# A change to a kernel

A Trainium2 kernel in raw Bass. Each change is traced through the code before it is run; then its result is given, and at the end why.

## The inputs

From the reference program:

~~~python
D_MODEL = 1024
BATCH = 1
SEQ = 256
DEPTH = 2
EPS = 1e-6
ROPE_THETA = 10000.0
D_FF = 2816
GDN_HEADS = 4
GDN_DK = 128
GDN_DV = 128
GDN_CONV = 4
GDN_CHUNK = 64
RET_HEADS = 4
RET_DK = 64
RET_DV = 128
RET_CHUNK = 64
DIL_HEADS = 4
DIL_DH = 128
DIL_PATTERNS = ((128, 1), (512, 4), (2048, 16))
DIFF_HEADS = 4
DIFF_DK = 64
DIFF_DV = 128
Q_BLOCK = 128
GDN_QK_W = GDN_HEADS * GDN_DK
GDN_V_W = GDN_HEADS * GDN_DV
GDN_CONV_W = 2 * GDN_QK_W + GDN_V_W
RET_QK_W = RET_HEADS * RET_DK
RET_V_W = RET_HEADS * RET_DV
IN0_SPLITS = (GDN_CONV_W, GDN_V_W, GDN_HEADS, GDN_HEADS, RET_QK_W, RET_QK_W, RET_V_W, RET_V_W)
IN0_W = sum(IN0_SPLITS)
MIX0_W = GDN_V_W + RET_V_W
DIL_W = DIL_HEADS * DIL_DH
DIFF_QK_W = DIFF_HEADS * 2 * DIFF_DK
DIFF_V_W = DIFF_HEADS * DIFF_DV
IN1_SPLITS = (DIL_W, DIL_W, DIL_W, DIFF_QK_W, DIFF_QK_W, DIFF_V_W)
IN1_W = sum(IN1_SPLITS)
MIX1_W = DIL_W + DIFF_V_W
N_EVEN = (DEPTH + 1) // 2
N_ODD = DEPTH // 2
MIX_WIDTH = 1024
A_GROUPS = 4
CHUNK = 128
def setup_inputs(seed=0):
    out = dict(first_inputs(seed))
    for name, value in second_inputs(seed + 1).items():
        if name != "x":
            out[name + "_2"] = value
    return out
def setup_inputs(seed=0):
    import zlib
    import numpy as np
    out = dict(_drawn_inputs(seed))
    spreads = {}
    factors = {'l1_lambda_k1': 8.271,
     'l1_lambda_k2': 7.46,
     'sgu_ln_b_2': 3.824,
     'rwkv_w2_2': 3.825,
     'nsa_cmp_pos_k_2': 8.0,
     'moe_router_b_2': 4.307,
     'l0_ffn2_norm': 2.779,
     'l1_ffn2_norm': 2.936,
     'rwkv_k_k_2': 2.763,
     'rwkv_gn_b_2': 3.156,
     'nsa_cmp_pos_v_2': 2.91,
     'l1_ffn1_norm': 4.294,
     'l1_mix_norm': 3.362,
     'l1_diff_norm': 3.317}
    for name, (base, spread) in spreads.items():
        noise = np.random.default_rng([zlib.crc32(name.encode()), seed]).standard_normal(out[name].shape)
        drawn = base * np.exp(spread * noise) if base else spread * noise
        out[name] = jnp.asarray(drawn.astype(out[name].dtype))
    for name, factor in factors.items():
        out[name] = (out[name] * factor).astype(out[name].dtype)
    return out
~~~

## The kernel

This version passes the check below. Parts that the changes do not touch are left out, as marked.

~~~python
import math
from contextlib import ExitStack
import numpy as np
import concourse.bass as bass
from concourse import mybir
F32 = mybir.dt.float32
F32R = mybir.dt.float32r
BF16 = mybir.dt.bfloat16
ACT = mybir.ActivationFunctionType
ALU = mybir.AluOpType
AX = mybir.AxisListType
P = 128
SEQ, D_MODEL, D_FF = 256, 1024, 2816
TT = SEQ // P
KT = D_MODEL // P
# ... lines 16 to 18 left out
COLS = STEP // KT
SLOTS = 3
PART = STEP // 3
TURN = 6
HEADS = 4
LEVELS = 7
LAMBDA_INIT = 0.8 - 0.6 * math.exp(-0.3)
CMP_N, CMP_PAD = 15, 16
NETWORK = [("ffn", 0), ("delta", 1), ("ffn", 2), ("ffn", 3), ("attention", 4), ("ffn", 5), ("final", 0),
           ("rwkv", 6), ("ffn", 7), ("sparse", 8), ("moe", 9), ("final", 1)]
FF_STEPS, EXPERT_STEPS = D_FF // P, D_EXPERT // P
OUT_STEPS = -(-D_MODEL // COLS)
DELTA_T, DELTA_K = 4, 6
ATT_K = 8
RWKV_K, RWKV_T = 3, 5
SPARSE_K, SPARSE_T, SPARSE_C = 3, 6, 3
STEPS = {"ffn": FF_STEPS, "moe": EXPERTS * EXPERT_STEPS + 1, "final": 0, "delta": DELTA_T + DELTA_K + OUT_STEPS,
# ... lines 36 to 39 left out
        self.at, self.width = {}, 0
# ... lines 41 to 72 left out
def network_kernel(nc, x_in, stream, columns_in, rows_in, tables_in, gains_in, out, marks):
    ctx = ExitStack()
    with ctx:
        def sb(name, shape):
            return ctx.enter_context(nc.sbuf_tensor(name, shape, F32))
        def sem(name):
            return ctx.enter_context(nc.semaphore(name))
        ring = sb("ring", [P, SLOTS, STEP])
        X = sb("X", [P, TT, D_MODEL])
        hT_hi, hT_lo = (ctx.enter_context(nc.sbuf_tensor(n, [P, KT, SEQ], F32R)) for n in ("hT_hi", "hT_lo"))
        O = sb("O", [P, TT, D_MODEL])
# ... lines 84 to 92 left out
        warm, warm_exp, warm_silu = (sb(n, [P, 1]) for n in ("warm", "warm_exp", "warm_silu"))
        psum = ctx.enter_context(nc.psum_tensor("psum", [P, 8, 512], F32))
        class Arena:
# ... lines 96 to 100 left out
            def __call__(self, name, shape, dtype=F32):
                self.taken += 4 * math.prod(shape[1:])
                return self.own.enter_context(nc.sbuf_tensor(name, shape, dtype))
# ... lines 104 to 107 left out
        with Arena() as take:
            w_hi, w_lo = (take(n, [P, 2, STEP], F32R) for n in ("w_hi", "w_lo"))
            silu, gated = (take(n, [P, 2, SEQ]) for n in ("silu", "gated"))
# ... lines 111 to 115 left out
        def col(name):
            return columns[:, COLUMN[name]]
        def row(name):
            return rows[:, ROW[name]]
        def table(name):
            return tables[:, TABLE[name]]
# ... lines 122 to 125 left out
        ident, ones = table("ident"), table("ones")
# ... lines 127 to 132 left out
        lo_last_ready = sem("lo_last_ready")
# ... lines 134 to 152 left out
        rwkv, sparse, moe, proj, inverse = (stages[n] for n in ("rwkv", "sparse", "moe", "proj", "inverse"))
        def after(label):
            name, n = marks.get(label, ("norm_tensor", 1))
            return progress[name].sem, n
        bank_of, bank_order = {}, []
        def open_bank(pe, label):
            n = len(bank_order)
            bank_of[label] = n % 8
            bank_order.append(label)
            if n >= 8 and bank_order[n - 8] is not None:
                pe.wait_ge(*after(f"used {bank_order[n - 8]}"))
            return psum[:, n % 8, :]
# ... lines 165 to 170 left out
        def skip_banks(position):
            while len(bank_order) % 8 != position:
                bank_order.append(bank_order[len(bank_order) - 8])
        def bank(label):
            return psum[:, bank_of[label], :]
        first_step, total = [], 0
# ... lines 177 to 179 left out
        moe_first = total - sum(STEPS[kind] for kind, _ in NETWORK if kind == "moe")
# ... lines 181 to 184 left out
        def split_hi(act, g, gv, parts=range(3), freed=None):
# ... lines 186 to 195 left out
        def split_lo(dve, g, gv, parts=range(2)):
            k = in_ring(g, g)[0]
            for i in parts:
                dve.wait_ge(hi_ready, 2 * gv + i + 1)
                dve.tensor_tensor(part(w_lo, g, i), ring[:, k, i * PART:(i + 1) * PART], part(w_hi, g, i).bitcast(F32), ALU.subtract) \
                   .then_inc(lo_ready, 1)
        def split_lo_last(pool, g, gv):
            k = in_ring(g, g)[0]
            pool.wait_ge(hi_last_ready, gv + 1)
            pool.tensor_tensor(part(w_lo, g, 2), ring[:, k, 2 * PART:STEP], part(w_hi, g, 2).bitcast(F32), ALU.subtract) \
                .then_inc(lo_last_ready, 1)
# ... lines 207 to 217 left out
        def keep_warm(pe, bank_, n):
            for _ in range(n):
                pe.matmul(bank_.rearrange("p (o c) -> p o c", o=2), idle_w, idle_x, start=True, stop=True, skip_group_check=True)
# ... lines 221 to 284 left out
        def head_vector(dve, n, pairs=PAIRS):
            hi, lo = operand(n)
            for p in pairs:
                dve.wait_ge(*after(f"norm {n} hi {p}"))
# ... lines 289 to 293 left out
        def stats_scalar(act, n):
# ... lines 295 to 300 left out
            act.activation(rms[:, :], squares[:, :], ACT.Sqrt, bias=eps).then_inc(*norm.scalar(f"norm {n} root"))
            if NETWORK[n][0] == "ffn":
                act.activation(warm[:, :], eps, ACT.Silu)
        def stats_vector(dve, n, factor=None):
            dve.wait_ge(*after(f"norm {n} root"))
            dve.reciprocal(rstd[:, :], rms[:, :]).then_inc(*norm.vector(f"norm {n} rstd"))
            dve.wait_ge(*norm.vector.so_far())
            for t in range(TT):
                dve.tensor_scalar(rstd_diag[:, t, :], ident, rstd[:, t:t + 1], None, ALU.mult).then_inc(*norm.vector(f"norm {n} diag"))
# ... lines 310 to 320 left out
        def turn_tensor(pe, name, stage, tiles, sources, ts=range(TT), warm=(0, 0)):
            for t in ts:
                for q in range(0, tiles, 4):
# ... lines 324 to 329 left out
                    last.then_inc(*stage.tensor(f"{name} turn {t} {q}"))
        def turned(t, q):
            return (slice(None), slice(q, q + 4), slice(t * P, (t + 1) * P)), four(O[:, t, q * P:(q + 4) * P])
        def places(tiles, ts):
            return [(t, q) for t in ts for q in range(0, tiles, 4)]
        def turn_vector(dve, name, stage, tiles, ts=range(TT)):
            for t, q in places(tiles, ts):
                dve.wait_ge(*after(f"{name} hi {t} {q}"))
                at, _ = turned(t, q)
                dve.tensor_tensor(hT_lo[at], four(bank(f"{name} turn {t} {q}")), hT_hi[at].bitcast(F32), ALU.subtract) \
                   .then_inc(*stage.vector(f"{name} hT {t} {q}"))
                marks[f"used {name} turn {t} {q}"] = marks[f"{name} hT {t} {q}"]
        def turn_scalar(act, name, stage, tiles, ts=range(TT)):
            for t, q in places(tiles, ts):
                act.wait_ge(*after(f"{name} turn {t} {q}"))
                act.activation(hT_hi[turned(t, q)[0]], four(bank(f"{name} turn {t} {q}")), ACT.Copy).then_inc(*stage.scalar(f"{name} hi {t} {q}"))
        def wait_hT(eng, name, t=TT - 1, k=KT - 1):
            eng.wait_ge(*after(f"{name} hT {t} {k - k % 4}"))
        def four(ap):
            return ap.rearrange("p (m c) -> p m c", m=4)
# ... lines 350 to 361 left out
        def proj_tensor(pe, name, g0, kinds, source, tiles=KT, between={}, after_first=None, warm=0, after_tile={}, keep_last=False):
# ... lines 363 to 397 left out
        def proj_copies_scalar(act, name, at, kinds, place, between={}, ahead=False, later={}):
            g0 = first_step[at]
            act.wait_ge(*after(f"norm {at} rstd"))
            for n, (s, kind, j) in enumerate(proj_tiles(kinds)):
# ... lines 402 to 407 left out
                if owner(n, kind) == 0:
                    act.wait_ge(*after(f"{name} {s} {j}"))
                    (dst, src), = place(s, j, bank(f"{name} {s} {j}"))
                    act.activation(dst, src, ACT.Copy, scale=rstd[:, j:j + 1]).then_inc(*proj.scalar(f"used {name} {s} {j}"))
        def proj_copies_vector(dve, name, at, kinds, place, between={}, ahead=False, later={}, lasts=()):
            g0, row_kept = first_step[at], False
            for n, (s, kind, j) in enumerate(proj_tiles(kinds)):
# ... lines 415 to 420 left out
                if s in lasts and j == 0 and s + 1 < len(kinds) + ahead:
                    dve.wait_ge(lo_last_ready, g0 + s + 1)
# ... lines 423 to 431 left out
                places_ = place(s, j, bank(f"{name} {s} {j}"))
                scales = place(s, j, rstd_row) if kind != "k" else places_
                for i, ((dst, src), (_, scale)) in enumerate(zip(places_, scales)):
                    if kind == "k":
                        ins = dve.tensor_scalar(dst, src, rstd[:, j:j + 1], None, ALU.mult)
# ... lines 437 to 444 stand in the diff
            for mine in range(2):
                for _, s, j in [x for x in tiles if x[0] == mine][-1:]:
                    eng.wait_ge(*after(f"used {name} {s} {j}"))
        def out_tensor(pe, name, at, tiles=KT, after_first=None, warm=0, turns=2):
            g0, into_ffn = first_step[at] + STEPS[NETWORK[at][0]] - OUT_STEPS, NETWORK[at + 1][0] == "ffn"
            if into_ffn:
                skip_banks(0 if after_first is None else 8 - turns)
            heads = {(1, 0): lambda: head_tensor(pe, at + 1, (0,)), (2, 0): lambda: head_tensor(pe, at + 1, (1, 2))}
            routes = {(1, 0): lambda: route_turn_tensor(pe, at + 1, 0), (1, 1): lambda: router_tensor(pe, range(0, 2), True),
# ... lines 454 to 476 stand in the diff
                split_hi(act, g0 + OUT_STEPS, g0 + OUT_STEPS, freed=f"{name} out {OUT_STEPS - 2} {TT - 1}")
                head_scalar(act, at + 1, (1, 2))
                split_hi(act, g0 + OUT_STEPS + 1, g0 + OUT_STEPS + 1, (0, 1), freed=f"{name} out {OUT_STEPS - 1} {TT - 1}")
        def out_pool(pool, at, first=0):
            g0 = first_step[at] + STEPS[NETWORK[at][0]] - OUT_STEPS
            if NETWORK[at + 1][0] == "moe":
                route_pool(pool, at + 1)
# ... lines 484 to 496 stand in the diff
                dve.tensor_tensor(X[:, j, c0:c1], X[:, j, c0:c1], bank(f"{name} out {s} {j}")[:, 0:c1 - c0], ALU.add) \
                   .then_inc(*proj.vector(f"used {name} out {s} {j}"))
                for k in range(KT):
# ... lines 500 to 514 left out
        def out_turn_vector(dve, name, at, stage, tiles=KT, meanwhile=None):
# ... lines 516 to 530 left out
        def ffn_loop(eng, n, step):
            turns = (n - 2) // TURN
# ... lines 533 to 537 left out
        def ffn_tensor(pe, at):
# ... lines 539 to 566 left out
            def down(s, sv, first, last):
                g = g0 + s
                pe.wait_ge(lo_last_ready, g0 + sv + 1)
# ... lines 570 to 600 left out
        def ffn_scalar(act, at):
            n, g0, f0 = STEPS[NETWORK[at][0]], first_step[at], ffn_steps_before[at]
            def step(s, sv):
# ... lines 604 to 606 left out
                act.activation(up_sums[:, s % 2, :, :], up_half(s, 1), ACT.Copy).then_inc(ffn_extra_kept, 1)
# ... lines 608 to 622 left out
        def ffn_vector(dve, at, factor):
            n, g0, f0 = STEPS[NETWORK[at][0]], first_step[at], ffn_steps_before[at]
            def step(s, sv):
# ... lines 626 to 638 left out
                dve.tensor_tensor(gated[:, s % 2, :], silu[:, s % 2, :], sums[:, 1, :], ALU.mult).then_inc(ffn_gated, 1)
                dve.wait_ge(ffn_gated, 2 * (f0 + sv) + 1)
                dve.tensor_copy(act_hi[:, s % 2, :], gated[:, s % 2, :]).then_inc(ffn_gated, 1)
# ... lines 642 to 670 left out
        def inverse_vector(dve, name, A, T, U, AM, meanwhile=None, begun=False, at_level={}, ahead={}):
# ... lines 672 to 695 left out
        def inverse_scalar(act, name, U, Y, meanwhile=None, at_level={}):
# ... lines 697 to 710 left out
        def inverse_pool(pool, name, A, AM, at_level={}):
# ... lines 712 to 719 left out
        def inverse_tensor(pe, name, T, U, Y, AM, warm=0, meanwhile=None, at_level={}):
# ... lines 721 to 801 left out
        def delta_tensor(pe, at):
# ... lines 803 to 892 left out
            gated = [f"delta gated {t}" for t in range(TT)]
# ... lines 894 to 896 left out
        def delta_scalar(act, at):
            def does(label, *args, **kw):
                act.activation(*args, **kw).then_inc(*delta.scalar(label))
            def activate(s):
                mine = slice(3 * s, 3 * s + 3)
                act.wait_ge(*after(f"delta conv {s}"))
                does(f"delta silu {s}", d_qkv[:, mine, :], d_qkv[:, mine, :], ACT.Silu)
                if 3 * s < 8:
                    mine = slice(3 * s, min(3 * s + 3, 8))
# ... lines 906 to 949 left out
            def root(t, label):
                mine = slice(8 * t, 8 * t + 8)
                act.wait_ge(*after(label))
                act.wait_ge(*after(f"used delta ro {t}"))
                does(f"delta o square {t}", d_out_square[:, t, :], O[:, t, :], ACT.Square)
                act.wait_ge(*after(f"delta o sum {t}"))
                does(f"delta o root {t}", d_rms[:, mine], d_sum[:, mine], ACT.Sqrt, scale=1.0 / P, bias=eps)
# ... lines 957 to 962 left out
        def delta_vector(dve, at):
            def does(label, op, *args, wait=None):
                op(*args).then_inc(*delta.vector(label))
            def settle():
                dve.wait_ge(*delta.vector.so_far())
# ... lines 968 to 970 left out
            def normalise(t):
                mine, y = slice(8 * t, 8 * t + 8), O[:, t, :].rearrange("p (h d) -> p h d", d=P)
# ... lines 973 to 1105 left out
        def turn_unit_tensor(pe, stage, label, s, source, warm=0):
# ... lines 1107 to 1132 left out
        def attention_tensor(pe, at):
# ... lines 1134 to 1156 left out
            def mixed(side, t):
# ... lines 1158 to 1189 left out
        def attention_scalar(act, at):
            def does(label, *args, **kw):
                act.activation(*args, **kw).then_inc(*attn.scalar(label))
# ... lines 1193 to 1207 left out
            def root(t):
                act.wait_ge(*after(f"attn square sum {t}"))
                does(f"attn root {t}", a_small[:, 16 + 4 * t:20 + 4 * t], a_small[:, 8 + 4 * t:12 + 4 * t], ACT.Sqrt, scale=1.0 / P, bias=eps)
# ... lines 1211 to 1230 left out
        def attention_vector(dve, at):
            def does(label, op, *args):
                op(*args).then_inc(*attn.vector(label))
            def settle():
                dve.wait_ge(*attn.vector.so_far())
# ... lines 1236 to 1258 left out
            def combine(i):
                mine = slice(4 * i, 4 * i + 4)
# ... lines 1261 to 1445 left out
            def does(label, *args, **kw):
                act.activation(*args, **kw).then_inc(*sparse.scalar(label))
# ... lines 1448 to 1491 left out
        def sparse_vector(dve, at):
            def does(label, op, *args):
                op(*args).then_inc(*sparse.vector(label))
            def settle():
                dve.wait_ge(*sparse.vector.so_far())
# ... lines 1497 to 1549 left out
            def weights(i):
                S, r = n_S[:, 4 * i:4 * i + 4, :], n_sum[:, 4 * i:4 * i + 4, :]
                softmax_tail_vector(dve, sparse, f"sparse {i}", S, r)
                for b in range(3):
                    gate = n_gate[:, 0 if b == 0 else 1, 1 + i // 2, 4 * (i % 2):4 * (i % 2) + 4]
# ... lines 1555 to 1557 left out
            dve.wait_ge(*after("used sparse hid turned 1"))
# ... lines 1559 to 1565 left out
            for par in range(2):
                dve.wait_ge(*after(f"sparse cs {par}"))
# ... lines 1568 to 1582 left out
            dve.wait_ge(*after("sparse c exp"))
# ... lines 1584 to 1597 left out
        with Arena() as take:
# ... lines 1599 to 1617 left out
            r_a, r_kk, r_ld, r_c, r_e2 = (take(f"r_{i}", [P, 4, SEQ]) for i in ("a", "kk", "ld", "c", "e2"))
# ... lines 1619 to 1627 left out
        r_A, r_T, r_Y, r_L, r_R, r_B, r_AM = (r_flat[name] for name in ("A", "T", "Y", "L", "R", "B", "AM"))
        r_U = [r_flat["U0"], r_flat["U1"]]
        r_pm = r_pb[:, :, 1:1 + SEQ]
# ... lines 1631 to 1634 left out
        r_rk, r_more = (O[:, t, :].rearrange("p (c t) -> p c t", c=4) for t in range(TT))
        R_KINDS = "t" * (RWKV_T - 1) + "v" + "a" * RWKV_K
        WA, GATE, KEY, REC, VAL = 0, 1, 2, 6, 10
# ... lines 1638 to 1646 left out
        def rwkv_tensor(pe, at):
# ... lines 1648 to 1666 left out
            def spread():
                for i in range(2):
# ... lines 1669 to 1671 left out
                    for j in range(2):
                        for t in range(TT):
                            for par in range(2):
                                c = 8 * t + 2 * (2 * i + j) + par
                                ins = pe.matmul(b[64 * par:64 * par + 64, j * SEQ + t * P:j * SEQ + (t + 1) * P],
# ... lines 1677 to 1713 stand in the diff
                    for c in range(4):
                        ins = pe.transpose(b[:, c * P:(c + 1) * P], x[:, c0 + c, 0:P], ident)
                    ins.then_inc(*rwkv.tensor(f"rwkv {name}"))
            def gating(t, gs):
                b = open_bank(pe, f"rwkv sgu {t}") if gs[0] == 0 else bank(f"rwkv sgu {t}")
                pe.wait_ge(*after(f"rwkv sgu scaled {t}"))
                for g in gs:
                    pe.matmul(b[:, g * P:(g + 1) * P], col("sgu_w")[:, g * P:(g + 1) * P], r_tok[:, t, 512 + g * P:512 + (g + 1) * P], start=True, stop=False)
                    ins = pe.matmul(b[:, g * P:(g + 1) * P], col("sgu_w")[:, g * P:(g + 1) * P], row("ln_b")[:, g * P:(g + 1) * P], start=False, stop=True)
                if gs[-1] == 3:
                    ins.then_inc(*rwkv.tensor(f"rwkv sgu {t}"))
            def turn(t, q):
                b = open_bank(pe, f"rwkv turn {t} {q}")
                pe.wait_ge(*after(f"rwkv gated {t}" if q else f"rwkv sgu done {t}"))
                for k in range(4):
                    ins = pe.transpose(b[:, k * P:(k + 1) * P], O[:, t, (q + k) * P:(q + k + 1) * P], ident)
                ins.then_inc(*rwkv.tensor(f"rwkv turn {t} {q}"))
# ... lines 1731 to 1736 left out
            def right_side(half, c):
                b = open_bank(pe, f"rwkv rhs {half} {c}")
                if c == 0:
                    pe.wait_ge(*after(f"used rwkv L {half} 1"))
# ... lines 1741 to 1747 left out
            def solved(half, c, warm=0):
                b = open_bank(pe, f"rwkv sa {half} {c}")
                keep_warm(pe, b, warm)
                for par in range(2):
                    pe.wait_ge(*after(f"rwkv{half} U {LEVELS - 1} {par}"))
# ... lines 1753 to 1756 left out
            def result(half, c, warm=0):
                b = open_bank(pe, f"rwkv y {half} {c}")
                keep_warm(pe, b, warm)
                pe.wait_ge(*after(f"used rwkv B {half} 1"))
                pe.wait_ge(*after(f"used rwkv sa {half} {c}"))
                for ti in range(2):
                    from_state(b, half, c, ti, r_pm, REC)
                    for _, par, hh, m, v in heads(half, c)[2 * ti:2 * ti + 2]:
                        pe.matmul(b[:, hh * 64:hh * 64 + 64], r_R[:, m, :], v, start=c == 0, stop=False)
                        ins = pe.matmul(b[:, hh * 64:hh * 64 + 64], r_B[:, m, :], r_sa[:, hh, :], start=False, stop=c == 0 or par == 1)
                ins.then_inc(*rwkv.tensor(f"rwkv y {half} {c}"))
            def state(half):
                b = open_bank(pe, f"rwkv ds {half}")
                pe.wait_ge(*after("used rwkv bt"))
                pe.wait_ge(*after(f"used rwkv sa {half} 0"))
                for ti in range(2):
                    tile = slice((2 * half + ti) * P, (2 * half + ti + 1) * P)
# ... lines 1774 to 1789 stand in the diff
            state(1)
            result(1, 0)
            right_side(1, 1)
            gating(1, range(2, 4))
            solved(1, 1)
            turn(0, 0)
            result(1, 1)
            turn(1, 0)
            turn(0, 4)
            out_tensor(pe, "rwkv", at, after_first=lambda: turn(1, 4), turns=1, warm=6)
        def rwkv_scalar(act, at):
            def does(label, *args, **kw):
                act.activation(*args, **kw).then_inc(*rwkv.scalar(label))
            def gates():
                act.wait_ge(*after("rwkv mixed 0"))
                does("rwkv tanh", r_pm[0:64, WA, :], r_pm[0:64, WA, :], ACT.Tanh)
                does("rwkv gate", r_pm[:, GATE, :], r_pm[:, GATE, :], ACT.Sigmoid)
                act.wait_ge(*after("rwkv mixed 1"))
# ... lines 1808 to 1838 left out
            wait_proj(act, "rwkv", R_KINDS, range(RWKV_T, RWKV_T + RWKV_K))
# ... lines 1840 to 1844 left out
            def key_rows():
                for name, dst in (("kt", r_kt), ("bt", r_bt)):
                    act.wait_ge(*after(f"rwkv {name}"))
                    does(f"used rwkv {name}", dst[:, :], bank(f"rwkv {name}"), ACT.Copy)
            def group_squares(t):
                act.wait_ge(*after("rwkv sgu mean"))
                if t > 0:
                    act.wait_ge(*after("rwkv sgu var"))
# ... lines 1853 to 1855 left out
            def group_root():
                act.wait_ge(*after("rwkv sgu var"))
                does("rwkv sgu root", r_gsum[:, 3, :], r_gsum[:, 2, :], ACT.Sqrt, scale=1.0 / P, bias=ln_eps)
            def group_norm(t):
                act.wait_ge(*after("rwkv sgu shift"))
                for g in range(4):
                    x, i = r_tok[:, t, 512 + g * P:512 + (g + 1) * P], 4 * t + g
# ... lines 1863 to 1869 stand in the diff
            def right_side(half, c):
                act.wait_ge(*after(f"rwkv rhs {half} {c}"))
                does(f"used rwkv rhs {half} {c}", r_rhs.rearrange("p h d -> p (h d)"), bank(f"rwkv rhs {half} {c}")[:, 0:SEQ], ACT.Copy)
            def solved(half, c):
                act.wait_ge(*after(f"rwkv sa {half} {c}"))
                does(f"used rwkv sa {half} {c}", r_sa.rearrange("p h d -> p (h d)"), bank(f"rwkv sa {half} {c}")[:, 0:SEQ], ACT.Copy, scale=-1.0)
            def root(t, half):
                i = 8 * t + 4 * half
# ... lines 1878 to 1898 stand in the diff
            def gated(t):
                pool.wait_ge(*after(f"rwkv shifted {t}"))
                pool.wait_ge(*after(f"used rwkv g {t}"))
                pool.tensor_tensor(r_add[:, t, :], r_add[:, t, :], r_g[:, t, :], ALU.mult).then_inc(*rwkv.pool(f"rwkv add {t}"))
            def scaled(t):
                pool.wait_ge(*after(f"rwkv add {t}"))
                pool.tensor_tensor(r_g[:, t, :], r_g[:, t, :], row("gn_g"), ALU.mult).then_inc(*rwkv.pool(f"rwkv scale {t}"))
# ... lines 1906 to 1916 stand in the diff
            def settle():
                dve.wait_ge(*rwkv.vector.so_far())
            def groups(x, n):
# ... lines 1920 to 1926 left out
            def normalise(t, half):
                c = slice(256 * half, 256 * half + 256)
                y, r = O[:, t, 512 + 256 * half:768 + 256 * half], r_stat[:, 4, 8 * t + 4 * half:8 * t + 4 * half + 4]
                dve.wait_ge(*after(f"rwkv y root {t} {half}"))
# ... lines 1931 to 1941 left out
            def mix(s):
                wait_proj(dve, "rwkv", R_KINDS, [s])
# ... lines 1944 to 1951 left out
            def group_mean():
                dve.wait_ge(*after("rwkv gelu"))
                does("rwkv sgu mean", dve.tensor_scalar, r_gsum[:, 1, :], r_gsum[:, 0, :], -1.0 / P, None, ALU.mult)
            def group_scale():
                dve.wait_ge(*after("rwkv sgu root"))
# ... lines 1957 to 1959 left out
            def gating(t):
                dve.wait_ge(*after(f"rwkv sgu {t}"))
# ... lines 1962 to 1976 left out
            def exponents():
                settle()
                does(None, dve.tensor_scalar, r_mid[:, :, :], r_c.rearrange("p c (h t) -> p c h t", h=2)[:, :, :, P - 1], 0.5, None, ALU.mult)
                dve.wait_ge(*after("rwkv kn root"))
# ... lines 1981 to 1987 left out
            key = r_pm[:, KEY:KEY + 4, :]
            def keys():
# ... lines 1990 to 1995 left out
                for i in range(2):
                    mine = r_kk[:, 2 * i:2 * i + 2, :]
                    dve.wait_ge(*after(f"rwkv spread {i}"))
                    does(f"used rwkv spread {i}", dve.tensor_tensor, mine, mine, bank(f"rwkv spread {i}").rearrange("p (c t) -> p c t", c=2), ALU.mult)
                settle()
                does("rwkv b", dve.tensor_tensor, r_a[:, :, :], r_kk[:, :, :], r_a[:, :, :], ALU.mult)
            def bonus():
                for c in range(4):
# ... lines 2004 to 2018 stand in the diff
            masks = {"A": (r_A, "strict"), "L": (r_L, "upper"), "R": (r_R, "incl_t"), "B": (r_B, "incl_t")}
            def masked(half, name):
                dst, mask = masks[name]
                for par in range(2):
                    dve.wait_ge(*after(f"rwkv {name} {half} {par}"))
                    does(f"used rwkv {name} {half} {par}", dve.scalar_tensor_tensor, dst[:, 4 * par:4 * par + 4, :],
                         four(bank(f"rwkv {name} {half} {par}")), 1e30, over(table(mask), 4), ALU.min, ALU.mult)
            def state(half):
                dve.wait_ge(*after(f"rwkv ds {half}"))
                for ti in range(2):
                    does(f"rwkv s1 {half} {ti}", dve.scalar_tensor_tensor, r_s1[:, ti, :], bank(f"rwkv ds {half}")[:, ti * P:(ti + 1) * P],
                         r_f[:, 2 * half + ti:2 * half + ti + 1], table("pair_ones"), ALU.mult, ALU.mult)
                marks[f"used rwkv ds {half}"] = marks[f"rwkv s1 {half} 1"]
            def result(half, c):
                dve.wait_ge(*after(f"rwkv y {half} {c}"))
                y, mean = bank(f"rwkv y {half} {c}")[:, 0:SEQ], r_stat[:, 5, 8 * c + 4 * half:8 * c + 4 * half + 4]
                does(None, dve.tensor_reduce, mean, groups(y, 64), AX.X, ALU.add)
                settle()
                does(None, dve.tensor_scalar, mean, mean, 1.0 / 64, None, ALU.mult)
# ... lines 2038 to 2046 stand in the diff
                dve.wait_ge(*after(f"rwkv hi {t} {q}"))
                place, _ = turned(t, q)
                does(f"rwkv hT {t} {q}", dve.tensor_tensor, hT_lo[place], four(bank(f"rwkv turn {t} {q}")), hT_hi[place].bitcast(F32), ALU.subtract)
                marks[f"used rwkv turn {t} {q}"] = marks[f"rwkv hT {t} {q}"]
# ... lines 2051 to 2060 stand in the diff
            state(1)
            result(1, 0)
            gating(1)
            variances(0, 1)
            g = first_step[at] + len(R_KINDS)
            split_lo(dve, g, g, (0,))
            normalise(0, 1)
# ... lines 2068 to 2080 stand in the diff
        with Arena() as take:
            take.beyond_split("m_filler")
            take("m_kept", [P, 8 * SEQ + D_MODEL])
# ... lines 2084 to 2123 left out
        def route_copy_scalar(act, p, ts=range(TT)):
# ... lines 2125 to 2127 left out
            act.activation(m_xT[:, 2 * p:2 * p + 2, c], src[:, :, c], ACT.Copy).then_inc(*moe.scalar(f"used moe turn {p}"))
            for t in ts:
                marks[f"moe xT {p} {t}"] = marks[f"used moe turn {p}"]
        def route_scalar(act, n):
# ... lines 2132 to 2137 left out
            def rounded(s, t):
                act.wait_ge(*after(f"moe xg {s} {t}"))
                act.activation(hn_hi[:, t, out_piece(s)], O[:, t, out_piece(s)], ACT.Copy).then_inc(*moe.scalar(f"moe hn hi {s} {t}"))
            def root(t):
                act.wait_ge(*after(f"moe square 2 {t}"))
                act.wait_ge(*after("moe partial"))
                act.activation(rms[:, t:t + 1], m_squares[:, 2, t:t + 1], ACT.Sqrt, bias=m_partial[:, t:t + 1]) \
                   .then_inc(*moe.scalar(f"moe root {t}"))
# ... lines 2146 to 2166 left out
        def route_pool(pool, n):
            g0 = moe_first - OUT_STEPS
            def scaled(s, t):
                c = out_piece(s)
                pool.wait_ge(*after(f"x {n} {t} {c.stop // P - 1}"))
                pool.tensor_tensor(O[:, t, c], X[:, t, c], gain_row[:, c], ALU.mult).then_inc(*moe.pool(f"moe xg {s} {t}"))
            def less_rounded(s, t):
                c = out_piece(s)
                pool.wait_ge(*after(f"moe hn hi {s} {t}"))
# ... lines 2176 to 2217 left out
            return any(what == "result" for _, what, _ in jobs(m, tiles))
# ... lines 2219 to 2383 left out
        def experts_scalar(act, at, tiles):
# ... lines 2385 to 2402 left out
            def result(e, parity):
# ... lines 2404 to 2441 left out
            def does(label, op, *args):
                op(*args).then_inc(*moe.vector(label))
            def settle():
                dve.wait_ge(*moe.vector.so_far())
# ... lines 2446 to 2509 left out
        def experts_vector(dve, at, tiles):
# ... lines 2511 to 2521 left out
            def result(e, parity):
# ... lines 2523 to 2579 left out
                  "rwkv": {"tensor": rwkv_tensor, "scalar": rwkv_scalar, "vector": rwkv_vector, "pool": rwkv_pool},
# ... lines 2581 to 2663 left out
        def _(sp):
# ... lines 2665 to 2686 left out
            turns = max(moe_first // SLOTS - 1, 0)
# ... lines 2688 to 2726 left out
    at = 0
# ... lines 2728 to 2821 left out
    for half, theta, dim in ((32, 10000.0, 64), (64, 10000.0, 128), (8, 500000.0, 16)):
# ... lines 2823 to 2850 left out
        out = nc.dram_tensor("result", a["x"].shape, F32, kind="ExternalOutput").ap()
# ... lines 2852 to 2854 left out
~~~

## The check

Each version is built for the chip and then run in the instruction-level simulator with its race detector on. The run must end, and the outputs must be finite and agree with the reference within bounds. A version can fail by a data race, a semaphore race, a deadlock, NaN or inf, wrong values, a read of memory that it has not written, or a refusal by the build. The simulator fills memory that was never written with NaN and refuses most reads of bytes that still belong to an earlier tile. The race detector takes semaphore waits and drains, with what follows from them, as order. Queue order serves between TensorE's matmuls and transposes, except in the row-tile case below; on another engine it does not order a compute instruction's write after an earlier compute instruction's read, whatever the distance. It also counts as data races, when nothing orders them, two engines on one PSUM bank and 32-partition quadrant, reads included; two matmuls from different row tiles of one tiling mode into one bank and quadrant; and two Pool instructions in which different Q7 cores both read or both write the same 16 partitions, the cores being counted from each operand's start partition. A wait on an engine's compute instruction covers its earlier compute instructions. Most reads of SBUF or PSUM bytes last written under another tensor's name are refused, padding included.

## Change 1, to the kernel above

~~~diff
--- before.py
+++ after.py
@@ -437,8 +437,12 @@
                     else:
                         ins = dve.tensor_tensor(dst, src, scale, ALU.mult)
                     ins.then_inc(*proj.vector(f"used {name} {s} {j}" if i == len(places_) - 1 else None))
-        def proj_pool(pool, g0, n):
+        def proj_pool(pool, g0, n, lasts=()):
             for g in range(g0 + 1, g0 + n):
+                if g - g0 - 1 in lasts:
+                    continue
+                if g - g0 - 2 in lasts:
+                    pool.wait_ge(lo_last_ready, g)
                 split_lo_last(pool, g, g)
         def wait_proj(eng, name, kinds, steps=range(99)):
             tiles = [(owner(n, kind), s, j) for n, (s, kind, j) in enumerate(proj_tiles(kinds)) if s in steps]
@@ -454,23 +458,26 @@
                       (2, 0): lambda: [route_turn_tensor(pe, at + 1, p) for p in (1, 2)]}
             proj_tensor(pe, f"{name} out", g0, "k" * OUT_STEPS, name, tiles, after_first=after_first, warm=warm,
                         after_tile=heads if into_ffn else routes, keep_last=into_ffn)
-        def out_scalar(act, at, name, done, stage, tiles=KT, meanwhile=None, ahead=False):
+        def out_scalar(act, at, name, done, stage, tiles=KT, meanwhile=None, ahead=False, turned=None):
             g0 = first_step[at] + STEPS[NETWORK[at][0]] - OUT_STEPS
-            if meanwhile is None:
+            if meanwhile is None and turned is None:
                 turn_scalar(act, name, stage, tiles, range(TT - 1))
             act.wait_ge(*after(done))
             if NETWORK[at + 1][0] == "moe":
                 load_gain_row(act, 2)
             if not ahead:
                 split_hi(act, g0, g0)
-            if meanwhile is not None:
-                turn_scalar(act, name, stage, tiles, range(TT - 1))
-                meanwhile()
-            turn_scalar(act, name, stage, tiles, range(TT - 1, TT))
+            if turned is not None:
+                turned()
+            else:
+                if meanwhile is not None:
+                    turn_scalar(act, name, stage, tiles, range(TT - 1))
+                    meanwhile()
+                turn_scalar(act, name, stage, tiles, range(TT - 1, TT))
             if NETWORK[at + 1][0] == "moe":
                 route_scalar(act, at + 1)
                 return
-            for g in range(g0 + 1, g0 + OUT_STEPS):
+            for g in range(g0 + max(1, ahead), g0 + OUT_STEPS):
                 split_hi(act, g, g)
             if NETWORK[at + 1][0] == "ffn":
                 head_scalar(act, at + 1, (0,))
@@ -484,13 +491,13 @@
                 return
             for g in range(g0 + first, g0 + OUT_STEPS + 1):
                 split_lo_last(pool, g, g)
-        def out_vector(dve, name, at):
+        def out_vector(dve, name, at, ahead=1):
             g0, into_ffn = first_step[at] + STEPS[NETWORK[at][0]] - OUT_STEPS, NETWORK[at + 1][0] == "ffn"
             into_moe = NETWORK[at + 1][0] == "moe"
             if into_moe:
                 router_vector(dve, at + 1)
             for s, kind, j in proj_tiles("k" * OUT_STEPS):
-                if j == 0 and g0 + s + 1 < moe_first:
+                if j == 0 and ahead <= s + 1 and g0 + s + 1 < moe_first:
                     split_lo(dve, g0 + s + 1, g0 + s + 1)
                 c0, c1 = s * COLS, min((s + 1) * COLS, D_MODEL)
                 dve.wait_ge(*after(f"{name} out {s} {j}"))
@@ -1677,37 +1684,37 @@
                                                 r_kn[:, c:c + 1].to_broadcast([P, 64]), ident, start=True, stop=True)
                     ins.then_inc(*rwkv.tensor(f"rwkv spread {i}"))
             proj_tensor(pe, "rwkv", g0, R_KINDS, at, between={2: lora, 3: key_norms, 5: spread})
-            pe.wait_ge(*after(f"rwkv mixed {RWKV_T - 1}"))
-            for t in range(TT):
-                b = open_bank(pe, f"rwkv v {t}")
-                for c in range(4):
-                    ins = pe.transpose(b[:, c * P:(c + 1) * P], r_pm[:, VAL + c, t * P:(t + 1) * P], ident)
-                ins.then_inc(*rwkv.tensor(f"rwkv v {t}"))
-            pe.wait_ge(*after("rwkv gate"))
-            for t in range(TT):
-                b = open_bank(pe, f"rwkv g {t}")
-                pe.matmul(b, r_pm[:, GATE, t * P:(t + 1) * P], col("g2"), start=True, stop=True).then_inc(*rwkv.tensor(f"rwkv g {t}"))
-            def bonus():
-                b = open_bank(pe, "rwkv bonus")
-                keep_warm(pe, b, 2)
-                pe.wait_ge(*after("rwkv rk"))
-                for t in range(TT):
-                    for c in range(4):
-                        ins = pe.matmul(b[:, 8 * t + 2 * c:8 * t + 2 * c + 2], r_rk[:, c, t * P:(t + 1) * P], table("pair_sel"), start=True, stop=True)
-                ins.then_inc(*rwkv.tensor("rwkv bonus"))
             def matrix(half, name):
                 operands = {"A": ((r_kk, 0), (r_a, 0)), "L": ((r_pm, KEY), (r_kk, 0)), "R": ((r_pm, KEY), (r_pm, REC)), "B": ((r_a, 0), (r_pm, REC))}
                 (x, x0), (y, y0) = operands[name]
                 for par in range(2):
                     b = open_bank(pe, f"rwkv {name} {half} {par}")
-                    if half == 0 and par == 0:
-                        pe.wait_ge(*after("rwkv decayed keys" if name == "A" else "rwkv decayed"))
+                    if par == 0:
+                        pe.wait_ge(*after(f"rwkv decayed keys {half}" if name == "A" else f"rwkv decayed {half}"))
                     for ti in range(2):
                         for c in range(2):
                             m = 2 * ti + c
                             ins = pe.matmul(b[:, m * P:(m + 1) * P], chunk_of(x, x0 + 2 * half + ti, c, par), chunk_of(y, y0 + 2 * half + ti, c, par),
                                             start=True, stop=True)
                     ins.then_inc(*rwkv.tensor(f"rwkv {name} {half} {par}"))
+            matrix(0, "A")
+            pe.wait_ge(*after(f"rwkv mixed {RWKV_T - 1}"))
+            for t in range(TT):
+                b = open_bank(pe, f"rwkv v {t}")
+                for c in range(4):
+                    ins = pe.transpose(b[:, c * P:(c + 1) * P], r_pm[:, VAL + c, t * P:(t + 1) * P], ident)
+                ins.then_inc(*rwkv.tensor(f"rwkv v {t}"))
+            pe.wait_ge(*after("rwkv gate"))
+            for t in range(TT):
+                b = open_bank(pe, f"rwkv g {t}")
+                pe.matmul(b, r_pm[:, GATE, t * P:(t + 1) * P], col("g2"), start=True, stop=True).then_inc(*rwkv.tensor(f"rwkv g {t}"))
+            def bonus():
+                b = open_bank(pe, "rwkv bonus")
+                pe.wait_ge(*after("rwkv rk"))
+                for t in range(TT):
+                    for c in range(4):
+                        ins = pe.matmul(b[:, 8 * t + 2 * c:8 * t + 2 * c + 2], r_rk[:, c, t * P:(t + 1) * P], table("pair_sel"), start=True, stop=True)
+                ins.then_inc(*rwkv.tensor("rwkv bonus"))
             def key_rows():
                 for name, x, c0 in (("kt", r_pm, KEY), ("bt", r_a, 0)):
                     b = open_bank(pe, f"rwkv {name}")
@@ -1774,16 +1781,16 @@
                     pe.matmul(b[:, ti * P:(ti + 1) * P], r_kt[:, tile], r_v[:, 0, tile], start=True, stop=False)
                     ins = pe.matmul(b[:, ti * P:(ti + 1) * P], r_bt[:, tile], r_sa[:, 2 * ti:2 * ti + 2, :], start=False, stop=True)
                 ins.then_inc(*rwkv.tensor(f"rwkv ds {half}"))
-            matrix(0, "A")
             bonus()
-            matrix(0, "L")
-            matrix(0, "R")
-            inverse_tensor(pe, "rwkv0", r_T, r_U[0], r_Y, r_AM, 4, meanwhile=lambda: (matrix(0, "B"), key_rows()),
-                           at_level={5: lambda: (right_side(0, 0), matrix(1, "A"))})
-            solved(0, 0, 2)
+            inverse_tensor(pe, "rwkv0", r_T, r_U[0], r_Y, r_AM, 0, meanwhile=lambda: matrix(0, "L"),
+                           at_level={1: lambda: matrix(0, "R"), 2: lambda: matrix(0, "B"), 4: lambda: (matrix(1, "A"), key_rows()),
+                                     5: lambda: right_side(0, 0)})
+            matrix(1, "L")
+            solved(0, 0)
             inverse_tensor(pe, "rwkv1", r_T, r_U[1], r_Y, r_AM, 0, meanwhile=lambda: (state(0), result(0, 0)),
-                           at_level={1: lambda: right_side(0, 1), 2: lambda: (solved(0, 1), matrix(1, "L")), 3: lambda: result(0, 1),
+                           at_level={1: lambda: right_side(0, 1), 2: lambda: solved(0, 1), 3: lambda: result(0, 1),
                                      4: lambda: matrix(1, "R"), 5: lambda: (right_side(1, 0), matrix(1, "B"))})
+            skip_banks(4)
             gating(0, range(4))
             solved(1, 0)
             gating(1, range(2))
@@ -1863,7 +1870,7 @@
                     does(f"rwkv sgu normed {t}", x, x, ACT.Identity, scale=r_gsum[:, 4, i:i + 1], bias=r_gsum[:, 5, i:i + 1])
             def bonus(t):
                 act.wait_ge(*after("used rwkv bonus"))
-                act.wait_ge(*after("rwkv decayed"))
+                act.wait_ge(*after("rwkv decayed 1"))
                 for h in range(8):
                     c = slice(64 * h, 64 * h + 64)
                     does(f"rwkv bonus v {t}", r_add[:, t, c], r_v[:, t, c], ACT.Copy, scale=r_bonus[:, t, h:h + 1])
@@ -1878,21 +1885,32 @@
                 act.wait_ge(*after(f"rwkv y var {t} {half}"))
                 does(f"rwkv y root {t} {half}", r_stat[:, 4, i:i + 4], r_stat[:, 3, i:i + 4], ACT.Sqrt, scale=1.0 / 64, bias=gn_eps)
             g = first_step[at] + len(R_KINDS)
-            inverse_scalar(act, "rwkv0", r_U[0], r_Y, meanwhile=key_rows,
-                           at_level={1: lambda: group_squares(0), 2: lambda: group_squares(1), 3: lambda: (group_root(), bonus(0)),
-                                     4: lambda: group_norm(0), 5: lambda: (right_side(0, 0), group_norm(1)), 6: lambda: bonus(1)})
+            inverse_scalar(act, "rwkv0", r_U[0], r_Y,
+                           at_level={1: lambda: group_squares(0), 2: lambda: group_squares(1), 3: group_root,
+                                     4: lambda: (key_rows(), group_norm(0)), 5: lambda: (right_side(0, 0), group_norm(1)), 6: lambda: bonus(0)})
             solved(0, 0)
-            inverse_scalar(act, "rwkv1", r_U[1], r_Y, at_level={1: lambda: right_side(0, 1), 2: lambda: solved(0, 1), 4: lambda: root(0, 0),
+            inverse_scalar(act, "rwkv1", r_U[1], r_Y, at_level={1: lambda: right_side(0, 1), 2: lambda: solved(0, 1), 3: lambda: bonus(1), 4: lambda: root(0, 0),
                                                                 5: lambda: right_side(1, 0), 6: lambda: root(1, 0)})
             solved(1, 0)
             split_hi(act, g, g, freed=f"rwkv1 dU {LEVELS - 1} 1")
             right_side(1, 1)
+            solved(1, 1)
             root(0, 1)
-            solved(1, 1)
-            out_scalar(act, at, "rwkv", "used rwkv sgu 0", rwkv, meanwhile=lambda: root(1, 1), ahead=True)
-        R_LASTS = ()
+            def turn(t, q):
+                act.wait_ge(*after(f"rwkv turn {t} {q}"))
+                place, bank_ = turned(t, q)[0], bank(f"rwkv turn {t} {q}")
+                does(f"rwkv hi {t} {q}", hT_hi[place], four(bank_), ACT.Copy)
+            def turns():
+                for t, q in ((0, 0), (1, 0), (0, 4)):
+                    turn(t, q)
+                split_hi(act, g + 1, g + 1, (0,), freed="rwkv y 1 1")
+                root(1, 1)
+                split_hi(act, g + 1, g + 1, (1, 2), freed="rwkv y 1 1")
+                turn(1, 4)
+            out_scalar(act, at, "rwkv", "used rwkv sgu 0", rwkv, ahead=2, turned=turns)
+        R_LASTS = (len(R_KINDS) - 2,)
         def rwkv_pool(pool, at):
-            proj_pool(pool, first_step[at], len(R_KINDS))
+            proj_pool(pool, first_step[at], len(R_KINDS), R_LASTS)
             def shifted(t):
                 pool.wait_ge(*after(f"rwkv bonus v {t}"))
                 pool.tensor_tensor(r_add[:, t, :], r_add[:, t, :], row("gn_b"), ALU.add).then_inc(*rwkv.pool(f"rwkv shifted {t}"))
@@ -1906,11 +1924,11 @@
             def gate_scaled(t):
                 pool.wait_ge(*after(f"rwkv sgu normed {t}"))
                 pool.tensor_tensor(r_tok[:, t, 512:1024], r_tok[:, t, 512:1024], row("ln_g"), ALU.mult).then_inc(*rwkv.pool(f"rwkv sgu scaled {t}"))
-            inverse_pool(pool, "rwkv0", r_A, r_AM, at_level={4: lambda: shifted(0), 5: lambda: gate_scaled(0), 6: lambda: gate_scaled(1)})
-            inverse_pool(pool, "rwkv1", r_A, r_AM, at_level={1: lambda: gated(0), 2: lambda: shifted(1), 3: lambda: gated(1), 4: lambda: scaled(0),
-                                                             5: lambda: scaled(1)})
-            pool.wait_ge(lo_last_ready, first_step[at] + len(R_KINDS) + 1)
-            out_pool(pool, at, 1)
+            inverse_pool(pool, "rwkv0", r_A, r_AM, at_level={5: lambda: gate_scaled(0), 6: lambda: gate_scaled(1)})
+            inverse_pool(pool, "rwkv1", r_A, r_AM, at_level={1: lambda: shifted(0), 2: lambda: gated(0), 3: lambda: scaled(0), 4: lambda: shifted(1),
+                                                             5: lambda: gated(1), 6: lambda: scaled(1)})
+            pool.wait_ge(lo_last_ready, first_step[at] + len(R_KINDS) + 2)
+            out_pool(pool, at, 2)
         def rwkv_vector(dve, at):
             def does(label, op, *args):
                 op(*args).then_inc(*rwkv.vector(label))
@@ -2004,15 +2022,22 @@
                     does("rwkv rk", dve.scalar_tensor_tensor, r_rk[:, c, :], r_pm[:, REC + c, :], col("r_k")[:, c:c + 1], r_pm[:, KEY + c, :], ALU.mult, ALU.mult)
             proj_copies_vector(dve, "rwkv", at, R_KINDS, r_place, lasts=R_LASTS,
                                later={1: lambda: mix(0), 2: lambda: mix(1), 3: lambda: mix(2), 4: running_sums, 5: lambda: (exponents(), mix(3)),
-                                      6: lambda: (mix(4), keys()), 7: bonus})
-            dve.wait_ge(*after("rwkv e1p"))
-            settle()
-            does(None, dve.tensor_tensor, r_kk[:, :, :], r_kk[:, :, :], r_ld[:, :, :], ALU.mult)
-            does("rwkv decayed keys", dve.tensor_tensor, r_a[:, :, :], r_a[:, :, :], r_e2[:, :, :], ALU.mult)
-            dve.wait_ge(*after("rwkv exp"))
-            does(None, dve.tensor_tensor, key, key, r_e2[:, :, :], ALU.mult)
-            rec = r_pm[:, REC:REC + 4, :]
-            does("rwkv decayed", dve.tensor_tensor, rec, rec, r_c[:, :, :], ALU.mult)
+                                      6: lambda: (mix(4), keys())})
+            def decayed_keys(half):
+                mine = slice(2 * half, 2 * half + 2)
+                dve.wait_ge(*after("rwkv e1p"))
+                settle()
+                does(None, dve.tensor_tensor, r_kk[:, mine, :], r_kk[:, mine, :], r_ld[:, mine, :], ALU.mult)
+                does(f"rwkv decayed keys {half}", dve.tensor_tensor, r_a[:, mine, :], r_a[:, mine, :], r_e2[:, mine, :], ALU.mult)
+            def decayed(half):
+                mine = slice(2 * half, 2 * half + 2)
+                key_, rec = (r_pm[:, i + 2 * half:i + 2 * half + 2, :] for i in (KEY, REC))
+                dve.wait_ge(*after("rwkv exp"))
+                settle()
+                does(None, dve.tensor_tensor, key_, key_, r_e2[:, mine, :], ALU.mult)
+                does(f"rwkv decayed {half}", dve.tensor_tensor, rec, rec, r_c[:, mine, :], ALU.mult)
+            decayed_keys(0)
+            bonus()
             def bonus_sums():
                 dve.wait_ge(*after("rwkv bonus"))
                 does("used rwkv bonus", dve.tensor_copy, r_bonus.rearrange("p t h -> p (t h)"), bank("rwkv bonus")[:, 0:16])
@@ -2038,9 +2063,11 @@
                 settle()
                 does(f"used rwkv y {half} {c}", dve.tensor_tensor, groups(O[:, c, 512 + 256 * half:768 + 256 * half], 64), groups(y, 64), wide(mean, 64),
                      ALU.subtract)
+            def next_matrix():
+                dve.wait_ge(*after(f"rwkv0 AM {LEVELS - 1} 1"))
+                masked(1, "A")
             def next_half():
                 dve.wait_ge(*after(f"rwkv0 Y {LEVELS - 1} 1"))
-                masked(1, "A")
                 settle()
                 inverse_begin(dve, r_A, r_AM)
             def turn(t, q):
@@ -2051,10 +2078,11 @@
             masked(0, "A")
             settle()
             inverse_vector(dve, "rwkv0", r_A, r_T, r_U[0], r_AM,
-                           meanwhile=lambda: (bonus_sums(), masked(0, "L"), masked(0, "R"), group_mean(), masked(0, "B")),
-                           at_level={4: group_scale}, ahead={LEVELS - 1: next_half})
-            inverse_vector(dve, "rwkv1", r_A, r_T, r_U[1], r_AM, begun=True, meanwhile=lambda: (state(0), result(0, 0)),
-                           at_level={2: lambda: masked(1, "L"), 3: lambda: result(0, 1), 4: lambda: masked(1, "R"), 5: lambda: masked(1, "B")},
+                           meanwhile=lambda: (decayed(0), bonus_sums(), decayed_keys(1), masked(0, "L")),
+                           at_level={1: lambda: (group_mean(), masked(0, "R")), 2: lambda: masked(0, "B"), 3: lambda: decayed(1), 4: group_scale,
+                                     5: next_matrix}, ahead={LEVELS - 1: next_half})
+            inverse_vector(dve, "rwkv1", r_A, r_T, r_U[1], r_AM, begun=True, meanwhile=lambda: (masked(1, "L"), state(0), result(0, 0)),
+                           at_level={3: lambda: result(0, 1), 4: lambda: masked(1, "R"), 5: lambda: masked(1, "B")},
                            ahead={3: lambda: variances(0, 0), 5: lambda: variances(1, 0), 6: lambda: normalise(0, 0)})
             gating(0)
             normalise(1, 0)
@@ -2068,13 +2096,16 @@
             split_lo(dve, g, g, (1,))
             split_lo_last(dve, g, g)
             turn(0, 0)
+            turn(1, 0)
             turn(0, 4)
             result(1, 1)
             variances(1, 1)
-            turn(1, 0)
+            split_lo(dve, g + 1, g + 1, (0,))
             normalise(1, 1)
+            split_lo(dve, g + 1, g + 1, (1,))
+            split_lo_last(dve, g + 1, g + 1)
             turn(1, 4)
-            out_vector(dve, "rwkv", at)
+            out_vector(dve, "rwkv", at, ahead=2)
         MOE_STEPS = EXPERTS * EXPERT_STEPS
         UP_BANK, AUX_BANK, DOWN_LAG = 4, 6, 2
         CHUNKS = [(t, h) for t in range(TT) for h in range(2)]
~~~

### Trace

1. The diff hunk by hunk.
- `proj_pool` gains `lasts`: Pool skips `split_lo_last` for some steps and waits on `lo_last_ready`.
- `out_scalar` gains `turned`, which replaces its turn copies, and `out_vector` gains `ahead`; `ahead` now selects their `split_hi` and `split_lo` steps.
- On TensorE, `matrix(0, "A")` moves ahead of the v and g work. Its waits become `decayed keys {half}` and `decayed {half}`. B, R, L and `key_rows` move among the levels. `matrix(1, "L")` moves out of level 2 of `rwkv1` to before `solved(0, 0)`. `skip_banks(4)` is added.
- On ScalarE, `bonus` waits for `rwkv decayed 1`; `key_rows` moves to level 4; `bonus(1)` moves into `rwkv1`; a new `turns` splits step g+1.
- `R_LASTS` becomes `(6,)`, and the Pool levels shift.
- On VectorE, decay is cut into halves, `masked(1, "A")` moves to level 5, `masked(1, "L")` moves into the `meanwhile` of `rwkv1`, and step g+1 is split early.

2. `lo_last_ready`. `R_KINDS` is 4 + 1 + 3 = 8 long. Let b = `first_step[at]`. Pool runs g = b+1 to b+7. At g = b+7, `g - g0 - 1` is 6, so it is skipped. The wait would need g = b+8, outside the range. Pool therefore ends with b+6, count b+7. VectorE at s = 6 waits `lo_last_ready, g0 + s + 1` = b+7 and takes over. It then splits g = b+8 (count b+9) and g+1 = b+9 (count b+10). Pool's `wait_ge(lo_last_ready, first_step[at] + len(R_KINDS) + 2)` is b+10, and `out_pool(pool, at, 2)` starts at b+10. The owners hand over with no gap.

3. Does splitting g+1 in parts deadlock? ScalarE order: part 0, `root(1, 1)`, parts 1 and 2, `turn(1, 4)`. VectorE order: `variances(1, 1)`, part 0, `normalise(1, 1)` (needs the root), part 1, last, `turn(1, 4)`. Each wait points at work placed earlier on the other queue. `out_scalar` resumes at `g0 + max(1, 2)`; `out_vector` needs `ahead <= s + 1`, so s = 1 gives g0+2. No step is split twice or missed. TensorE's `turn(1, 4)` waits for `rwkv gated 1`; the marking line is not printed, but `normalise(1, 1)` runs before VectorE blocks on the turn.

4. Turn order. TensorE issues (0,0), y 1 1, (1,0), (0,4). ScalarE copies (0,0), (1,0), (0,4), and VectorE now subtracts in that order too, before `result(1, 1)`. TensorE issues `result(1, 1)` before turn(1,0) and needs `used rwkv sa 1 1`, which ScalarE now does before `root(0, 1)`. That is consistent.

5. Half decay. `bonus()` reads KEY and REC undecayed, then `decayed(0)` overwrites them. VectorE queue order does not cover a write after a read, but `decayed` calls `settle()` first. `decayed_keys(0)` writes only `r_kk` and `r_a`. The halves use 2·half to 2·half+1, and `chunk_of(x, x0 + 2 * half + ti, ...)` reads the same tiles. `matrix` now waits for either half at par 0. The labels match.

6. `key_rows` at level 4 transposes `x[:, c0 + c, 0:P]` for c = 0..3, so it reads KEY+2 and KEY+3, written by `decayed(1)`. Does it wait for `rwkv decayed 1`? Its printed lines hold only `open_bank` and the transposes. `matrix(1, "A")` just before waits for `decayed keys 1`, which is earlier on VectorE. `decayed(1)` sits at VectorE level 3, so an inverse wait on VectorE's later work may cover it. Those lines are left out, so this stays a possible race.

7. `next_matrix` waits for `rwkv0 AM 6 1` at VectorE level 5. If VectorE made that block itself, it would hang. `inverse_pool` takes `r_A` and `r_AM`, so Pool may make it; the lines are left out. Nothing printed shows a cycle.

8. `r_L` has one copy: `masks` maps "L" to `(r_L, "upper")` with no half, and `masked` writes `dst[:, 4 * par:4 * par + 4, :]`. Par 0 and par 1 together fill all eight blocks, m = 2·ti + c, hence both chunks. When does half 0 finish with it? Its readers are `right_side(0, 0)` at level 5 of `rwkv0` and `right_side(0, 1)` at level 1 of `rwkv1`. The latter opens its own bank `rwkv rhs 0 1`, so its chunk's L·v product has to be formed there, from the c = 1 blocks. Its matmul lines are left out, but `result` shows the same pattern for `r_R` and `r_B`, and the wait `used rwkv L {half} 1` in `right_side` names L as an operand.

9. Before the change, TensorE issued `right_side(0, 1)` at level 1 and `matrix(1, "L")` at level 2. `masked(1, "L")` waits for `rwkv L 1 {par}`, and a wait on a TensorE matmul covers its earlier matmuls, so half 0 was read first. Now `matrix(1, "L")` comes before `solved(0, 0)`, so TensorE's order is L 1, sa 0 0, level 0 of `rwkv1` with ds 0 and y 0 0, then rhs 0 1. VectorE runs `meanwhile=lambda: (masked(1, "L"), state(0), result(0, 0))`. Its only wait for the L write is `rwkv L 1`, met before rhs 0 1 is issued. By rhs 0 1, `r_L` holds half 1.

10. Is that a race or an ordered wrong read? Chunk 1 needs the state `r_s1`, written by VectorE's `state(0)` after `masked(1, "L")`. TensorE must wait for `rwkv s1 0`. Such a wait places the overwrite before the read on every schedule. The detector then sees order, and the values are those of heads 4 to 7 in place of heads 0 to 3: finite, but wrong for tokens 128 to 255.

11. Do the siblings keep their order? R half 0 is last read by `result(0, 1)` at level 3, and `matrix(1, "R")` stays at level 4. B is at level 5. A is read for AM, and `masked(1, "A")` waits for the last AM block. Only L lost its place after its reader.

12. ScalarE `bonus(0)` at level 6 waits for `decayed 1`. Pool's `shifted(0)` follows at level 1 of `rwkv1`; `gated` and `scaled` follow in order, and each has a label wait. `skip_banks(4)` repeats old labels, so later waits stay on the true users of each bank.

13. Weighing: the overwrite of `r_L` before `right_side(0, 1)` follows from printed orders and holds on every schedule, given that the hidden matmul reads `r_L` for chunk 1. The missing `decayed 1` wait in `key_rows` is only a possible race. The forecast is finite values that differ from the reference, with a data race next in likelihood.

Verdict before the run: it gives wrong values (chance of passing: 23 in 100).

### Result

The version failed with a data race.

~~~text
RaceCondition: Single-core race (core 0)
READ(r_pb) without proper synchronization with prior op WRITE(r_pb) which is DVE instruction #1183, but this READ is only synchronized with DVE instructions through #1182.
Prior Instruction I-22190 : DVE TensorTensor wait:S[rwkv_vector]>=63 out=[dt.float32@r_pb_set+1029:[[3598, 128], [257, 2], [1, 256]]] in=[dt.float32@r_pb_set+1029:[[3598, 128], [257, 2], [1, 256]], dt.float32@r_e2_set+512:[[1024, 128], [1, 512]]] op=AluOpType.mult  update:S[rwkv_vector]++1
Current Instruction I-5526 :  PE Matmult out=[dt.float32@psum_set+2816:[[4096, 128], [1, 128]]] in=[dt.float32@tables_set+4:[[4782, 128], [1, 128]], dt.float32@r_pb_set+1029:[[3598, 128], [1, 128]]] start_tensor_calc=True stop_tensor_calc=True is_transpose=True tile_size=(128, 128) tile_position=(0, 0) 
~~~

## Trying a fix

Step 6 found it: TensorE's `key_rows` reads `r_pb` at 1029, which is `KEY+2`, at c = 2, synchronised through DVE #1182, while `decayed(1)` writes it as #1183. It needs a wait for `rwkv decayed 1`. The overwrite of `r_L`, steps 8 to 10, likely hides behind it.

~~~diff
--- before.py
+++ after.py
@@ -1717,4 +1717,5 @@
                 ins.then_inc(*rwkv.tensor("rwkv bonus"))
             def key_rows():
+                pe.wait_ge(*after("rwkv decayed 1"))
                 for name, x, c0 in (("kt", r_pm, KEY), ("bt", r_a, 0)):
                     b = open_bank(pe, f"rwkv {name}")
@@ -1786,8 +1787,7 @@
                            at_level={1: lambda: matrix(0, "R"), 2: lambda: matrix(0, "B"), 4: lambda: (matrix(1, "A"), key_rows()),
                                      5: lambda: right_side(0, 0)})
-            matrix(1, "L")
             solved(0, 0)
             inverse_tensor(pe, "rwkv1", r_T, r_U[1], r_Y, r_AM, 0, meanwhile=lambda: (state(0), result(0, 0)),
-                           at_level={1: lambda: right_side(0, 1), 2: lambda: solved(0, 1), 3: lambda: result(0, 1),
+                           at_level={1: lambda: right_side(0, 1), 2: lambda: (solved(0, 1), matrix(1, "L")), 3: lambda: result(0, 1),
                                      4: lambda: matrix(1, "R"), 5: lambda: (right_side(1, 0), matrix(1, "B"))})
             skip_banks(4)
@@ -2082,6 +2082,6 @@
                            at_level={1: lambda: (group_mean(), masked(0, "R")), 2: lambda: masked(0, "B"), 3: lambda: decayed(1), 4: group_scale,
                                      5: next_matrix}, ahead={LEVELS - 1: next_half})
-            inverse_vector(dve, "rwkv1", r_A, r_T, r_U[1], r_AM, begun=True, meanwhile=lambda: (masked(1, "L"), state(0), result(0, 0)),
-                           at_level={3: lambda: result(0, 1), 4: lambda: masked(1, "R"), 5: lambda: masked(1, "B")},
+            inverse_vector(dve, "rwkv1", r_A, r_T, r_U[1], r_AM, begun=True, meanwhile=lambda: (state(0), result(0, 0)),
+                           at_level={2: lambda: masked(1, "L"), 3: lambda: result(0, 1), 4: lambda: masked(1, "R"), 5: lambda: masked(1, "B")},
                            ahead={3: lambda: variances(0, 0), 5: lambda: variances(1, 0), 6: lambda: normalise(0, 0)})
             gating(0)
~~~

The wait covers both halves of keys and `r_a` before the transposes, and VectorE reaches `decayed(1)` at level 3, before TensorE's level 4 needs it. With L back at level 2 on both queues, `rwkv L 1` follows `right_side(0, 1)`, so the mask cannot overwrite half 0 early. The bank total is unchanged. What remains is a hidden aliasing race or a bank wait in the left-out inverse lines; a pass is more likely than not. Chance of passing: 77 in 100.

The patched version deadlocked.

~~~text
DeadlockException: Deadlock detected!
simulate(): machine quiescent with 45 timeline(s) still parked — deadlock:
  core 0 I-17138: parked on SemWait { wait: SyncWait { sync_type: semaphore, id: 153, ant_name: Some("inverse_tensor"), wait_mode: sem_ge_imm, wait_value: Some(63), wait_reg: None }, receive_overhead_ns: 8 }
  core 0 I-17140: parked on DeviceAcquire { device: Engine { engine: Activation, component: WAIT_STAGE }, role: OTHER, parts: DeviceParts { mask: 65535, mode: 0 } }
  core 0 I-17142: parked on DeviceAcquire { device: Engine { engine: Activation, component: WAIT_STAGE }, role: OTHER, parts: DeviceParts { mask: 65535, mode: 0 } }
  core 0 I-17143: parked on DeviceAcquire { device: Engine { engine: Activation, component: WAIT_STAGE }, role: OTHER, parts: DeviceParts { mask: 65535, mode: 0 } }
[cut]
~~~

### A second try, on top of the first

The report no longer shows the first race; a deadlock shows instead. ScalarE waits for `inverse_tensor` at 63; the lines giving that count are left out and the message is cut. It likely falls in `rwkv0`. The change opens `matrix(1, "A")`'s two banks and `key_rows`' two at level 4, but `masked(1, "A")`, which frees the A banks, runs only at VectorE level 5, behind `rwkv0 AM 6 1`. `open_bank` waits for the label eight back. After A 1 0 come A 1 1, kt and bt, leaving four banks before one must be reused, likely within level 4 or 5 of the inverse. VectorE's level 5 needs that work, so the waits close a cycle. The repair must open A no earlier than its release can follow: the order that passed, level 5 and `next_half`. `key_rows`, freed by ScalarE at level 4, can stay.

~~~diff
--- before.py
+++ after.py
@@ -1785,6 +1785,6 @@
             bonus()
             inverse_tensor(pe, "rwkv0", r_T, r_U[0], r_Y, r_AM, 0, meanwhile=lambda: matrix(0, "L"),
-                           at_level={1: lambda: matrix(0, "R"), 2: lambda: matrix(0, "B"), 4: lambda: (matrix(1, "A"), key_rows()),
-                                     5: lambda: right_side(0, 0)})
+                           at_level={1: lambda: matrix(0, "R"), 2: lambda: matrix(0, "B"), 4: key_rows,
+                                     5: lambda: (right_side(0, 0), matrix(1, "A"))})
             solved(0, 0)
             inverse_tensor(pe, "rwkv1", r_T, r_U[1], r_Y, r_AM, 0, meanwhile=lambda: (state(0), result(0, 0)),
@@ -2064,9 +2064,7 @@
                 does(f"used rwkv y {half} {c}", dve.tensor_tensor, groups(O[:, c, 512 + 256 * half:768 + 256 * half], 64), groups(y, 64), wide(mean, 64),
                      ALU.subtract)
-            def next_matrix():
-                dve.wait_ge(*after(f"rwkv0 AM {LEVELS - 1} 1"))
-                masked(1, "A")
             def next_half():
                 dve.wait_ge(*after(f"rwkv0 Y {LEVELS - 1} 1"))
+                masked(1, "A")
                 settle()
                 inverse_begin(dve, r_A, r_AM)
@@ -2080,6 +2078,6 @@
             inverse_vector(dve, "rwkv0", r_A, r_T, r_U[0], r_AM,
                            meanwhile=lambda: (decayed(0), bonus_sums(), decayed_keys(1), masked(0, "L")),
-                           at_level={1: lambda: (group_mean(), masked(0, "R")), 2: lambda: masked(0, "B"), 3: lambda: decayed(1), 4: group_scale,
-                                     5: next_matrix}, ahead={LEVELS - 1: next_half})
+                           at_level={1: lambda: (group_mean(), masked(0, "R")), 2: lambda: masked(0, "B"), 3: lambda: decayed(1), 4: group_scale},
+                           ahead={LEVELS - 1: next_half})
             inverse_vector(dve, "rwkv1", r_A, r_T, r_U[1], r_AM, begun=True, meanwhile=lambda: (state(0), result(0, 0)),
                            at_level={2: lambda: masked(1, "L"), 3: lambda: result(0, 1), 4: lambda: masked(1, "R"), 5: lambda: masked(1, "B")},
~~~

Matrix A of half 1 and its mask stand again where the passing kernel had them, so the banks from level 5 onward, and those of `rwkv1`, are opened and freed in that kernel's order. The bank total is unchanged, as is what `skip_banks(4)` adds. `key_rows` still waits for `rwkv decayed 1`, from VectorE's level 3. The risk is that the stall sits in the left-out inverse lines elsewhere, or that a later race was hidden. Chance of passing: 64 in 100.

The patched version passed the check.

The run confirms that the race and the deadlock are both gone; it was not run on a chip. The wait cures the race. The second patch gives up the early `matrix(1, "A")` and its earlier mask; the deadlock's place in `rwkv0` and the bank cycle are guesses at left-out lines. Moving L back gives up that early start; no run tested it alone.

## Why change 1 failed

In the kernel before, `matrix(0, "L")` waited for the single `rwkv decayed`, which covered all four blocks, ahead of `key_rows`. Halving the decay removed that cover. Besides the bank waits of `open_bank`, the only printed wait of `matrix(1, "A")` is for `rwkv decayed keys 1`, which VectorE issues before `decayed(1)`. The added wait suffices because its label is on the later `rec` product, and a wait on an engine's compute instruction covers its earlier compute instructions.

The rule that semaphore waits make the order is stated by the check. The Trainium skill's architecture overview also says engines run in parallel and synchronize only through semaphores, so on a chip undecayed keys could reach `r_kt` through the transposes; not run.

The guess for the deadlock rests on another rule: `open_bank` waits until the label eight openings back is used. The printed lines alone do not rule out a cycle through the wait for `rwkv0 AM 6 1` in `next_matrix` instead, which the second patch also removed. A bank must not be opened so early that its release waits for work which TensorE places behind the reuse of that bank. With `matrix(1, "A")` and its mask in their former places, the run ends.

The trace in hindsight. Step 6 reached the right place and then left it as "a possible race", hoping that an inverse wait would cover `decayed(1)`. Step 5 closed with "The labels match" after looking only at `matrix`, though `key_rows` reads both halves.

Step 7 asked only who makes the AM block. It did not count the banks that `matrix(1, "A")` and `key_rows` hold from level 4, where the deadlock may have arisen.

Step 13 ranked `r_L` first. Even if both faults are real, `key_rows` is at level 4 of `rwkv0`, before `right_side(0, 1)` in `rwkv1`, so its race is met earlier. Steps 9 and 10 went too far with "By rhs 0 1, `r_L` holds half 1" as a proven wrong read "on every schedule": the matmul lines of `right_side`, and any wait there for `rwkv s1 0`, are not printed. The `r_L` fault is likely, but no run shows it. The patched version does not have it: `matrix(1, "L")` and `masked(1, "L")` are back at level 2, after `right_side(0, 1)` at level 1.

To carry over. When one completion label is split into halves, list every reader of the whole buffer and find for each a printed wait that covers the last half. A reader for which none is found should be ranked as a likely race, whether it was moved or not, and not left to an unseen wait. When work that opens banks moves earlier, check that each bank's release can still come before the eighth opening after it.
